# A change to a kernel

A Trainium2 kernel in raw Bass. Each change is traced through the code before it is run; then its result is given, and at the end why.

## The inputs

From the reference program:

~~~python
D_MODEL = 1024
BATCH = 1
SEQ = 256
DEPTH = 1
POOL_WINDOWS = (2, 4, 8, 16)
POOL_GROUPS = 4
POOL_GROUP_DIM = 128
POOL_WIDTH = POOL_GROUPS * POOL_GROUP_DIM
ATTN_HEADS = 8
ATTN_HEAD_DIM = 128
ATTN_WIDTH = ATTN_HEADS * ATTN_HEAD_DIM
KV_DIM = ATTN_HEAD_DIM
IDX_HEADS = 4
IDX_DIM = 64
TOPK_MAX = 256
Q_BLOCK = 128
N_BUCKETS = 32
MAX_DISTANCE = 128
N_MEM = 256
MEM_HEADS = 4
MEM_HEAD_DIM = 128
MEM_WIDTH = MEM_HEADS * MEM_HEAD_DIM
D_FF = -(-8 * D_MODEL // (3 * 256)) * 256
EPS = 1e-6
IN_SPLITS = (POOL_WIDTH, ATTN_WIDTH, KV_DIM, KV_DIM, IDX_HEADS * IDX_DIM, IDX_DIM, IDX_HEADS, D_MODEL, D_MODEL)
IN_WIDTH = sum(IN_SPLITS)
DEPTH_2 = 2
N_A_LAYERS = DEPTH_2 // 2
N_B_LAYERS = DEPTH_2 - N_A_LAYERS
DN_ALPHA = (2.0 * DEPTH_2) ** 0.25
DN_BETA = (8.0 * DEPTH_2) ** -0.25
LN_EPS = 1e-5
FFN_DIM = int(math.ceil(8 * D_MODEL / 3 / 256)) * 256
SGU_HIDDEN = 4 * D_MODEL
SGU_HALF = SGU_HIDDEN // 2
SGU_GROUPS = 8
SGU_GROUP_DIM = SGU_HALF // SGU_GROUPS
def setup_inputs(seed=0):
    out = dict(first_inputs(seed))
    for name, value in second_inputs(seed + 1).items():
        if name != "x":
            out[name + "_2"] = value
    return out
def setup_inputs(seed=0):
    import zlib
    import numpy as np
    out = dict(_drawn_inputs(seed))
    spreads = {}
    factors = {'norm_mix_post': 3.62,
     'pool_scale': 3.472,
     'norm_mem_pre': 4.209,
     'norm_mem_kv': 2.9,
     'norm_mem_post': 4.056,
     'norm_ffn_pre': 3.812,
     'norm_ffn_post': 16.072,
     'rel_table_2': 4.115,
     'sgu_ln_g_2': 8.0,
     'sgu_ln_b_2': 51.23,
     'sgu_b_s_2': 4.786,
     'cmp_b1_2': 24.293}
    for name, (base, spread) in spreads.items():
        noise = np.random.default_rng([zlib.crc32(name.encode()), seed]).standard_normal(out[name].shape)
        drawn = base * np.exp(spread * noise) if base else spread * noise
        out[name] = jnp.asarray(drawn.astype(out[name].dtype))
    for name, factor in factors.items():
        out[name] = (out[name] * factor).astype(out[name].dtype)
    return out
~~~

## The kernel

This version passes the check below. Parts that the changes do not touch are left out, as marked.

~~~python
from contextlib import ExitStack
import numpy as np
import concourse.bass as bass
from concourse import mybir
F32 = mybir.dt.float32
F32R = mybir.dt.float32r
I32 = mybir.dt.int32
ALU = mybir.AluOpType
ACT = mybir.ActivationFunctionType
AX_X = mybir.AxisListType.X
P = 128
D = 1024
S = 256
KD = D // P
DFF = 2816
FC = 256
FSTEPS = DFF // FC
HEADS1, HEADS2 = 8, 16
NCMP = 15
# ... lines 20 to 28 left out
K_ID, K_HOT, K_TRI, K_ICNT, K_BLK, K_CMASK, K_REV, K_END = 0, 128, 640, 896, 960, 964, 996, 1124
# ... lines 30 to 45 left out
    for tb in range(2):
# ... lines 47 to 49 left out
def build(nc, A, out):
    ctx = ExitStack()
    with ctx:
        def sb(name, shape, dt=F32):
            return ctx.enter_context(nc.sbuf_tensor(name, shape, dt))
        def sem(name):
            return ctx.enter_context(nc.semaphore(name))
# ... lines 57 to 61 left out
        st_hi = sb("st_hi", [P, 16, S], F32R)
# ... lines 63 to 65 left out
        silu = sb("silu", [P, 2, FC])
        hidden = sb("hidden", [P, 2, FC])
        res = sb("res", [P, 2, D])
        tmp = sb("tmp", [P, 2, D])
        gb = sb("gb", [P, 2, D])
        con = sb("con", [P, K_END])
        vec = sb("vec", [P, V_END])
        table = sb("table", [P, P])
        sumsq = sb("sumsq", [P, 14])
        stats = sb("stats", [P, 2, 24])
        mv = sb("mv", [P, 2, 2])
# ... lines 77 to 88 stand in the diff
        reverse = con[:, K_REV:K_REV + P]
        def carve(start, *dims):
            n = int(np.prod(dims))
            a = big[:, start:start + n]
            if len(dims) == 2:
                return a.rearrange("p (a b) -> p a b", b=dims[1])
            if len(dims) == 3:
                return a.rearrange("p (a b c) -> p a b c", b=dims[1], c=dims[2])
            if len(dims) == 4:
                return a.rearrange("p (a b c d) -> p a b c d", b=dims[1], c=dims[2], d=dims[3])
            return a
        def view(ap, *dims):
            return bass.AP(ap.tensor, ap.offset, [list(ap.ap[0])] + [list(d) for d in dims])
# ... lines 102 to 131 left out
        bias2 = carve(0, HEADS2, S)
        shifted2 = carve(4096, HEADS2, S)
        q2 = carve(4096, HEADS2 // 2, S)
        k2 = carve(6144, 4, 2, S)
        probT2 = carve(8192, 2, 512)
        v2 = carve(9216, 2, 2, S)
# ... lines 138 to 146 stand in the diff
        cmp_gr = carve(13216, 2, 4, P)
        cmp_w2 = carve(14240, 2, 2, P)
        cmp_x = carve(14752, 2, 256)
        tmpf = tmp[:, :, :].rearrange("p a b -> p (a b)")
        cmp_p = tmpf[:, 0:1024].rearrange("p (x n) -> p x n", n=32)
        cmp_pT = tmpf[:, 1024:2048].rearrange("p (g t) -> p g t", g=4)
# ... lines 153 to 168 left out
        w_used = sem("w_used")
        bank_full = [sem(f"bank_full{b}") for b in range(8)]
        bank_read = [sem(f"bank_read{b}") for b in range(8)]
        hi_rounded = sem("hi_rounded")
# ... lines 173 to 183 left out
        exp_ready = sem("exp_ready")
        prob_ready = sem("prob_ready")
# ... lines 186 to 190 left out
        cmp_f_ready = sem("cmp_f_ready")
        cmp_gr_ready = sem("cmp_gr_ready")
# ... lines 193 to 199 stand in the diff
        pool_step = sem("pool_step")
        out_stored = sem("out_stored")
        unit_loads = []
        unit_len = []
        first = {}
# ... lines 205 to 208 left out
        def unit(w, k0, kt, c0, cols):
# ... lines 210 to 215 left out
        def columns_256(name, w, c0, n):
            first[name] = len(unit_loads)
            for j in range(n):
                unit(w, 0, KD, c0 + 256 * j, 256)
# ... lines 220 to 258 left out
        columns_256("v2", KV, 768, 1)
        columns_256("v2w", KV, 1280, 1)
        for slot in range(2):
            columns_256(("cin", slot), KV, 256 * slot, 1)
            first["cw1", slot] = len(unit_loads)
            for k0 in (0, 8):
                unit(A["cmp_w1_2"][slot], k0, 8, 0, 256)
# ... lines 266 to 274 stand in the diff
        GU = A["w_gate_up"]
        SWIGLU = [(GU[:, 0:DFF], GU[:, DFF:2 * DFF], A["w_down"])]
        for a, b in ((0, 0), (0, 1), (1, 0), (1, 1)):
            SWIGLU.append((A["ffn_w1_2"][a, b], A["ffn_w3_2"][a, b], A["ffn_w2_2"][a, b]))
        def at(base, i=0):
            return base + RING * i, base % RING, base // RING + i
        use = {}
# ... lines 282 to 286 left out
        def plan(key, bank, split=False, times=1, unit=None):
            use[key] = (bank, fills[bank])
            fills[bank] += times
            if unit is None:
                signal[key] = (bank_full[bank], signals[bank] + 1)
                signals[bank] += times
            else:
                signal[key] = (w_used, unit + 1)
            if split:
                plan_split(key, times)
        def plan_split(key, times=1):
# ... lines 298 to 303 left out
        def plan_st(name, tiles=KD):
# ... lines 305 to 389 left out
        plan("kc", 5)
        plan(("cg", 1), 0, unit=first["cw1", 1] + 1)
        plan_ffn(3)
        plan("k2", 4, unit=first["k2"])
# ... lines 394 to 414 stand in the diff
        plan_ffn(4)
        def bank(key):
            return ps[:, use[key][0], :]
        def full(key, i=0):
            s, n = signal[key]
            return s, n + i
        def read(key, i=0):
            b, n = use[key]
            return bank_read[b], n + 1 + i
        def is_full(key):
            return bank_full[use[key][0]], 1
        def is_read(key):
            return bank_read[use[key][0]], 1
# ... lines 428 to 452 left out
        ATT0 = {"self": 0, "mem": HEADS1, "nsa": HEADS1 + 4}
        block = ctx.enter_context(nc.Block())
        @block.sync
        def _(sp):
            for tb in range(2):
                sp.dma_start(res[:, tb, :], A["x"][0, tb * P:tb * P + P, :]).then_inc(x_loaded[tb], 16)
            sp.dma_start(ident, A["shape_consts"][:, K_ID:K_ID + P]).then_inc(ident_loaded, 16)
# ... lines 460 to 508 left out
        def _(pe):
            def room(key):
                b, n = use[key]
                if n:
                    pe.wait_ge(bank_read[b], n)
# ... lines 514 to 522 left out
            def features(u, tiles, k0=0, st=None):
                w = weights(u, KD, unit_len[u] // KD)
                for t, (c, o) in enumerate(tiles):
                    for k in range(KD):
                        if st is not None and t == 0 and k % 4 == 0:
                            wait_st(st, k // 4)
                        mm = product(o, [x[:, k, c:c + P] for x in w], [x[:, k0 + k, :] for x in (st_hi, st_lo)],
                                     k == 0, k == KD - 1)
                return mm
# ... lines 532 to 553 left out
            def wait_st(name, q):
                for tb in range(2):
                    pe.wait_ge(*read(("st", name, tb, q)))
# ... lines 557 to 646 left out
            def feature_pairs(name, n, k0=0, st=None):
                for j in range(n):
                    key = (name, j)
                    room(key)
                    features(first[name] + j, [(0, bank(key)[:, 0:S]), (P, bank(key)[:, S:2 * S])],
                             k0, st if j == 0 else None).then_inc(w_used, 1)
# ... lines 653 to 678 left out
            for t in range(HEADS1 + 3):
                h = t
                if h < HEADS1:
# ... lines 682 to 685 left out
                    L = bank(("L1", h))
# ... lines 687 to 690 left out
                if 0 <= h < HEADS1:
                    room(("T1", h))
                    pe.wait_ge(prob_ready, ATT0["self"] + h + 1)
                    T, pr = bank(("T1", h)), prob1[:, h % 3, :]
# ... lines 695 to 698 left out
                if 0 <= h < HEADS1:
                    room(("O1", h))
                    pe.wait_ge(*read(("T1", h)))
                    O, pT = bank(("O1", h)), probT1[:, h % 2, :]
# ... lines 703 to 879 left out
            def cmp_in(slot):
                key = ("cin", slot)
                room(key)
                features(first["cin", slot], [(0, bank(key)[:, 0:S]), (P, bank(key)[:, S:2 * S])]).then_inc(w_used, 1)
            def cmp_hidden(slot):
# ... lines 885 to 889 left out
                for half in range(2):
# ... lines 891 to 894 left out
                    mm.then_inc(w_used, 1)
            def cmp_turn(slot):
# ... lines 897 to 902 left out
                mm.then_inc(*is_full(key))
# ... lines 904 to 917 left out
            mm.then_inc(*is_full("kc"))
            cmp_hidden(1)
            swiglu(3)
            def keys2(name):
                room(name)
                features(first[name], [(0, bank(name)[:, 0:S]), (P, bank(name)[:, S:2 * S])]).then_inc(w_used, 1)
            keys2("k2")
            cmp_turn(1)
# ... lines 926 to 950 stand in the diff
                for f in range(2):
                    mm = pe.matmul(bank("vc")[:, g * 64:g * 64 + 64], cmp_gr[:, f, g, :],
                                   cmp_w2[:, 1, f, 0:64], start=f == 0, stop=f == 1)
            mm.then_inc(*is_full("vc"))
            pe.wait_ge(*read("g2"))
            room("g2T")
            for tb in range(2):
# ... lines 958 to 1031 stand in the diff
            chunked(first["o2"], 2, KD, lambda c, tb: ("y", "nsa", tb, c), tail=True, waits=heads2,
                    ahead=lambda: turn_st("ln4", res, 0, 0))
            swiglu(4, "ln4", res)
        @block.scalar
        def _(act):
            nxt = [0]
            chain = [0]
            def link(ins):
                chain[0] += 1
                ins.then_inc(act_step, 1)
                act.wait_ge(act_step, chain[0])
            def split(u, s, q, n=UNIT):
                act.wait_ge(raw_loaded[s], 32 * (q + 1))
                if not isinstance(u, int) or u >= RING:
                    act.wait_ge(w_used, u - 2)
                act.copy(whi[:, s, 0:n], raw[:, s, 0:n]).then_inc(whi_ready, 1)
            def upto(u):
                while nxt[0] <= min(u, UNITS - 1):
                    n = nxt[0]
                    split(*at(n), unit_len[n])
                    nxt[0] += 1
            def beside(u):
                upto(u + 2)
            def st_out(name, tb, tiles=KD, k0=0):
                for q in range(tiles // 4):
                    key = ("st", name, tb, q)
                    act.wait_ge(*full(key))
                    act.copy(st_hi[:, k0 + 4 * q:k0 + 4 * q + 4, tb * P:tb * P + P],
                             bank(key).rearrange("p (k t) -> p k t", k=4)).then_inc(hi_rounded, 1)
            def square(name, src, tb, junk):
                c = SQ[name, tb]
                act.activation(junk, src, ACT.Square, accum_out=sumsq[:, c:c + 1]).then_inc(sumsq_ready, 1)
# ... lines 1064 to 1132 left out
            for t in range(HEADS1 + 4):
# ... lines 1134 to 1137 left out
                if t < HEADS1:
                    b = t % 3
                    act.wait_ge(max_ready, ATT0["self"] + t + 1)
                    act.activation(prob1[:, b, 0:P], prob1[:, b, 0:P], ACT.Exp, bias=negmax[:, b, 0:1],
                                   accum_out=rowsum[:, b, 0:1])
                    act.activation(prob1[:, b, P:384], prob1[:, b, P:384], ACT.Exp, bias=negmax[:, b, 1:2],
                                   accum_out=rowsum[:, b, 1:2]).then_inc(exp_ready, 1)
# ... lines 1145 to 1315 left out
            def kv_out(name):
                br = int(name[-1] == "w")
                act.wait_ge(*full(name))
                act.copy(v2[:, :, br, :], bank(name).rearrange("p (a b) -> p a b", a=2)).then_inc(*is_read(name))
            def keys_out(name):
                br = int(name[-1] == "w")
                act.wait_ge(*full(name))
                for x in range(2):
                    for y in range(2):
                        mm = act.copy(k2[64 * x:64 * x + 64, y::2, br, :],
                                      bank(name)[64 * y:64 * y + 64, :].rearrange("p (a b) -> p a b", a=2))
                        if (x, y) != (1, 1):
                            link(mm)
                mm.then_inc(*is_read(name))
# ... lines 1330 to 1342 left out
            def cmp_round(slot):
                act.wait_ge(cmp_f_ready, 2 * slot + 1)
                fh = st_hi[:, 8:12, :].rearrange("p a b -> p (a b)")[:, 0:960]
                act.copy(fh, cmp_f[:, :, :].rearrange("p a b -> p (a b)")).then_inc(hi_rounded, 1)
            def cmp_hidden(slot):
                key = ("cg", slot)
                act.wait_ge(*full(key))
                act.copy(cmp_x[0:60, slot, :], bank(key)[0:60, 0:256]).then_inc(*is_read(key))
# ... lines 1351 to 1372 left out
            for j in range(4, 8):
                bias_out(("rev2", j), bias2[:, 2 * j:2 * j + 2, :])
            act.wait_ge(*full("kc"))
            act.copy(kc[:, :, :].rearrange("p a b -> p (a b)"), bank("kc")[:, 0:P]).then_inc(*is_read("kc"))
            beside(first["cw1", 1])
            beside(first["cw1", 1] + 1)
            cmp_hidden(1)
# ... lines 1380 to 1436 stand in the diff
            swiglu(4, "ln4")
        @block.vector
        def _(dve):
            nxt = [0]
            chain = [0]
            def link(ins):
                chain[0] += 1
                ins.then_inc(dve_step, 1)
                dve.wait_ge(dve_step, chain[0])
            def split(u, s, q, n=UNIT):
# ... lines 1447 to 1449 left out
                dve.tensor_tensor(wlo[:, s, 0:n], raw[:, s, 0:n], whi[:, s, 0:n].bitcast(F32),
                                  ALU.subtract).then_inc(wlo_ready, 1)
            def upto(u):
                while nxt[0] <= min(u, UNITS - 1):
                    n = nxt[0]
                    if n not in BY_POOL:
                        split(*at(n), unit_len[n])
                    nxt[0] += 1
            def beside(u):
                upto(u + 2)
            def st_out(name, tb, tiles=KD, k0=0, part=None):
                for q in range(tiles // 4):
# ... lines 1462 to 1464 left out
                    dve.wait_ge(hi_rounded, split_no[key] + 1)
                    hi, lo = (x[:, k0 + 4 * q:k0 + 4 * q + 4, tb * P:tb * P + P] for x in (st_hi, st_lo))
                    dve.tensor_tensor(lo, bank(key).rearrange("p (k t) -> p k t", k=4), hi.bitcast(F32),
                                      ALU.subtract).then_inc(*is_read(key))
# ... lines 1469 to 1474 left out
            def pre_norm(name, src, dst, tb):
                dve.wait_ge(gb_loaded[1], GB1[name])
                y = root(name, tb)
                for (h, a), (_, o) in zip(halves(src, tb), halves(dst, tb)):
                    dve.scalar_tensor_tensor(o, a, y, gb[:, 1, 512 * h:512 * h + 512], ALU.mult,
                                             ALU.mult).then_inc(xn_ready, 1)
            def post_norm_rms(n, name, tb):
                dve.wait_ge(gb_loaded[0], GB0[n])
                y = root(name, tb)
                for h, t in halves(tmp, tb):
                    key = ("y", n, tb, h)
                    dve.scalar_tensor_tensor(t, bank(key), y, gb[:, 0, 512 * h:512 * h + 512], ALU.mult,
                                             ALU.mult).then_inc(*is_read(key))
# ... lines 1488 to 1612 left out
            for t in range(HEADS1 + 4):
                if t < HEADS1:
                    b = t % 3
                    dve.wait_ge(*full(("L1", t)))
                    L = bank(("L1", t))
# ... lines 1618 to 1709 left out
            def swiglu(n):
# ... lines 1711 to 1716 left out
                def hidden_last(tb):
                    key = ("hid_last", n, tb)
                    dve.wait_ge(hi_rounded, split_no[key] + 1)
                    hi, lo = (x[:, 8:10, tb * P:tb * P + P] for x in (st_hi, st_lo))
# ... lines 1721 to 1782 left out
            def um_low(n):
                j = SGU_ORDER[n]
                dve.wait_ge(um_rounded, n + 1)
                hi, lo = (x[:, 2 * j:2 * j + 2, :] for x in (st_hi, st_lo))
# ... lines 1787 to 1823 left out
            def cmp_in(slot):
# ... lines 1825 to 1827 left out
                dve.tensor_tensor(view(cmp_f[:, 0, 0:1], (60, 16), (15, 4), (1, 15)),
                                  view(e[:, 0, 0:1], (1, 16), (P, 4), (8, 15)),
                                  view(pe_vec, (1, 16), (0, 4), (0, 15)), ALU.add).then_inc(cmp_f_ready, 1)
                fh, fl = (x[:, 8:12, :].rearrange("p a b -> p (a b)")[:, 0:960] for x in (st_hi, st_lo))
                dve.wait_ge(hi_rounded, split_no["cf", slot] + 1)
                dve.tensor_tensor(fl, cmp_f[:, :, :].rearrange("p a b -> p (a b)"), fh.bitcast(F32),
                                  ALU.subtract).then_inc(cmp_f_ready, 1)
# ... lines 1835 to 1846 left out
            beside(first["k2"])
            st_out("ln3", 0, k0=8)
            st_out("ln3", 1, k0=8)
            beside(first["k2w"])
            for j in range(4, 8):
                dve.wait_ge(*read(("rev2", j)))
# ... lines 1853 to 1920 stand in the diff
            for tb in range(2):
                sum_out("nsa", tb, 0, False)
            upto(first["ffn", 4])
            post_norm_ln("nsa", "ln4", False, early=True)
# ... lines 1925 to 1927 left out
        def _(pool):
            chain = [0]
            def link(ins):
                chain[0] += 1
                ins.then_inc(pool_step, 1)
                pool.wait_ge(pool_step, chain[0])
# ... lines 1934 to 1945 left out
            def split(u):
# ... lines 1947 to 1950 left out
                pool.tensor_tensor(wlo[:, s, 0:n], raw[:, s, 0:n], whi[:, s, 0:n].bitcast(F32),
                                   ALU.subtract).then_inc(wlo_ready, 1)
# ... lines 1953 to 1963 left out
            pool.dma_start(table[0:32, HEADS1:HEADS1 + HEADS2], A["rel_table_2"]).then_inc(table_loaded, 16)
# ... lines 1965 to 2044 left out
            pool.dma_start(shifted2[:, :, :], bass.AP(bias_rows, HEADS1 * 512,
                                                      [[1, P], [512, HEADS2], [1, S]])).then_inc(bias2_loaded, 16)
# ... lines 2047 to 2052 left out
            pool.memset(cmp_g[:, :, :, :], 0.0).then_inc(zeros_ready, 1)
            layer_norm(("ffn", 2), first["v2"])
            load_norm(3)
# ... lines 2056 to 2081 stand in the diff
            load_norm(5)
            for tb in range(2):
                var_root(("ffn", 4), tb)
_MATRICES = ["x", "mem", "norm_mix_pre", "norm_mem_kv", "norm_mem_pre", "norm_ffn_pre", "norm_mix_post", "w_in", "pool_w", "w_proj_pool", "w_proj_attn", "rel_bias_table",
             "w_out", "norm_mem_post", "w_q_mem", "w_kv_mem", "w_o_mem", "norm_ffn_post", "w_gate_up", "w_down",
             "rel_table_2", "ln_g_2", "ln_b_2", "ffn_w1_2", "ffn_w3_2", "ffn_w2_2", "sgu_w_in_2", "sgu_ln_g_2",
             "sgu_ln_b_2", "sgu_w_s_2", "sgu_w_out_2", "kv_w_2", "cmp_w1_2", "cmp_w2_2", "nsa_w_qg_2", "nsa_w_o_2"]
def _columns(v):
    return np.ascontiguousarray(np.asarray(v).reshape(-1, P).T)
def kernel(**inputs):
# ... lines 2092 to 2095 left out
    parts = [_columns(inputs["pool_scale"])]
# ... lines 2097 to 2101 left out
    A = {name: nc.dram_tensor(f"in_{name}", a.shape, mybir.dt.from_np(a.dtype), kind="ExternalInput").ap()
         for name, a in arrays.items()}
# ... lines 2104 to 2107 left out
~~~

## The check

Each version is built for the chip and then run in the instruction-level simulator with its race detector on. The run must end, and the outputs must be finite and agree with the reference within bounds. A version can fail by a data race, a semaphore race, a deadlock, NaN or inf, wrong values, a read of memory that it has not written, or a refusal by the build. The simulator fills memory that was never written with NaN and refuses most reads of bytes that still belong to an earlier tile. The race detector takes semaphore waits and drains, with what follows from them, as order. Queue order serves between TensorE's matmuls and transposes, except in the row-tile case below; on another engine it does not order a compute instruction's write after an earlier compute instruction's read, whatever the distance. It also counts as data races, when nothing orders them, two engines on one PSUM bank and 32-partition quadrant, reads included; two matmuls from different row tiles of one tiling mode into one bank and quadrant; and two Pool instructions in which different Q7 cores both read or both write the same 16 partitions, the cores being counted from each operand's start partition. A wait on an engine's compute instruction covers its earlier compute instructions. Most reads of SBUF or PSUM bytes last written under another tensor's name are refused, padding included.

## Change 1, to the kernel above

~~~diff
--- before.py
+++ after.py
@@ -77,12 +77,12 @@
         meansq = sb("meansq", [P, 48])
         rstd = sb("rstd", [P, 48])
         top8 = sb("top8", [P, 8])
-        rowmax = sb("rowmax", [P, 4, 4])
+        rowmax = sb("rowmax", [P, 6, 4])
         negmax = sb("negmax", [P, 3, 4])
-        rowsum = sb("rowsum", [P, 4, 4])
-        factor = sb("factor", [P, 4, 4])
+        rowsum = sb("rowsum", [P, 6, 4])
+        factor = sb("factor", [P, 6, 4])
         cmp_stat = sb("cmp_stat", [P, 3, 32])
-        big = sb("big", [P, 16000])
+        big = sb("big", [P, 16384])
         ps = ctx.enter_context(nc.psum_tensor("ps", [P, 8, 512], F32))
         bias_rows = nc.dram_tensor("bias_rows", [P, 512], F32)
         ident = con[:, K_ID:K_ID + P]
@@ -138,9 +138,9 @@
         kc = carve(10240, 4, 32)
         vc = carve(10368, 4, 4, 64)
         gate2 = carve(11392, 2, 48)
-        prob2 = carve(11488, 4, 768)
-        probT2b = carve(14560, 2, 256)
-        gateT2 = carve(15072, S)
+        prob2 = carve(11488, 6, 768)
+        probT2b = hidden
+        gateT2 = silu[:, 0, :]
         cmp_e = carve(11488, 4, P)
         cmp_f = carve(12000, 16, 60)
         cmp_g = carve(12960, 2, 4, 32)
@@ -193,7 +193,8 @@
         cmp_exp_in = sem("cmp_exp_in")
         cmp_exp_out = sem("cmp_exp_out")
         cmp_sum_ready = sem("cmp_sum_ready")
-        sums_inverted = sem("sums_inverted")
+        factor_ready = sem("factor_ready")
+        prob_end_ready = sem("prob_end_ready")
         cmp_p_ready = sem("cmp_p_ready")
         act_step = sem("act_step")
         dve_step = sem("dve_step")
@@ -266,9 +267,9 @@
         swiglu_units(3)
         columns_256("k2", KV, 512, 1)
         columns_256("k2w", KV, 1024, 1)
-        columns_256("q2", A["nsa_w_qg_2"][0], 0, 4)
         first["g2"] = len(unit_loads)
         unit(A["nsa_w_qg_2"][0], 0, KD, D, 48)
+        columns_256("q2", A["nsa_w_qg_2"][0], 0, 4)
         chunks_512("o2", A["nsa_w_o_2"][0], 0, 2, KD)
         swiglu_units(4)
         UNITS = len(unit_loads)
@@ -394,21 +395,25 @@
         plan(("cgT", 1), 6)
         plan("k2w", 5, unit=first["k2w"])
         plan_st("ln3")
+        plan("g2", 0, unit=first["g2"])
+        plan("vc", 7)
+        plan("g2T", 6)
         for j in range(4):
-            plan(("q2", j), j, unit=first["q2"] + j)
-        plan(("Lc", 0), 5)
-        plan(("Lc", 1), 7)
-        plan("g2", 4, unit=first["g2"])
-        plan("vc", 6)
-        plan("g2T", 4)
+            plan(("q2", j), 3, unit=first["q2"] + j)
+        plan(("Lc", 0, 0), 4)
+        plan(("Lc", 0, 1), 5)
         plan(("Tc", 0), 6)
-        plan(("Tc", 1), 7)
-        for h in range(HEADS2):
-            plan(("L2", h, 0), 2 * (h % 2))
-            plan(("L2", h, 1), 2 * (h % 2) + 1)
-            plan(("T2", h), 6 + h % 2)
+        plan(("Lc", 1, 0), 3)
+        plan(("Tc", 1), 3)
         for i in range(HEADS2 // 2):
+            plan(("L2a", i), 0)
+            plan(("L2", 2 * i), 1)
+            plan(("L2", 2 * i + 1), 2)
+            plan(("T2", 2 * i), 6)
+            plan(("T2", 2 * i + 1), 7)
             plan(("T2b", i), 5)
+            if i == 0:
+                plan(("Lc", 1, 1), 5)
             plan(("O2", i), 4, split=True)
         plan_y("nsa", first["o2"], 2)
         plan_st("ln4")
@@ -926,25 +931,103 @@
             keys2("k2w")
             for tb in range(2):
                 transpose_st("ln3", res, tb)
-            feature_pairs("q2", 4, 8, st="ln3")
-            for j in range(4):
-                pe.wait_ge(*read(("q2", j)))
-            for y in range(2):
-                room(("Lc", y))
-            for h in range(HEADS2):
-                g, j, r = h // 4, h % 4, 64 * (h % 2)
-                for tb in range(2):
-                    c = ((g * 2 + tb) * 2 + j // 2) * 16
-                    mm = pe.matmul(bank(("Lc", h % 2))[:, c:c + 16], q2[r:r + 64, h // 2, tb * P:tb * P + P],
-                                   kc[r:r + 64, g, 0:16], start=True, stop=True)
-                if h >= HEADS2 - 2:
-                    mm.then_inc(*is_full(("Lc", h % 2)))
             room("g2")
             w = weights(first["g2"], KD, 48)
             for k in range(KD):
+                if k % 4 == 0:
+                    wait_st("ln3", k // 4)
                 mm = product(bank("g2")[0:48, 0:S], [x[:, k, :] for x in w], [x[:, 8 + k, :] for x in (st_hi, st_lo)],
                              k == 0, k == KD - 1)
             mm.then_inc(w_used, 1)
+            def queries(j, parts=(0, 1)):
+                key = ("q2", j)
+                if 0 in parts:
+                    room(key)
+                mm = features(first["q2"] + j, [(P * x, bank(key)[:, S * x:S * x + S]) for x in parts], 8)
+                if 1 in parts:
+                    mm.then_inc(w_used, 1)
+            def scores2(i):
+                for h in ((2 * i,) if i % 2 == 0 else ()):
+                    pe.wait_ge(*read(("q2", h // 4)))
+                room(("L2a", i))
+                for tb, y in ((0, 0), (1, 1), (1, 0), (0, 1)):
+                    h, n, r = 2 * i + y, P * (tb + 1), 64 * y
+                    if tb:
+                        room(("L2", h))
+                        o = bank(("L2", h))
+                    else:
+                        o = bank(("L2a", i))[:, S * y:S * y + S]
+                    mm = pe.matmul(o.rearrange("p (a b) -> p a b", a=2), q2[r:r + 64, i, tb * P:tb * P + P],
+                                   k2[r:r + 64, i // 2, :, 0:n], start=True, stop=True)
+                    if tb:
+                        mm.then_inc(*is_full(("L2", h)))
+                mm.then_inc(*is_full(("L2a", i)))
+            def cmp_scores(a):
+                for j in (2 * a, 2 * a + 1):
+                    pe.wait_ge(*read(("q2", j)))
+                for y in range(2):
+                    room(("Lc", a, y))
+                for h in range(8 * a, 8 * a + 8):
+                    g, j, r = h // 4, h % 4, 64 * (h % 2)
+                    key = ("Lc", a, h % 2)
+                    for tb in range(2):
+                        c = (((g % 2) * 2 + tb) * 2 + j // 2) * 16
+                        mm = pe.matmul(bank(key)[:, c:c + 16], q2[r:r + 64, h // 2, tb * P:tb * P + P],
+                                       kc[r:r + 64, g, 0:16], start=True, stop=True)
+                    if h % 8 >= 6:
+                        mm.then_inc(*is_full(key))
+            def cmp_turn_p(a):
+                pe.wait_ge(cmp_p_ready, a + 1)
+                room(("Tc", a))
+                for g in (2 * a, 2 * a + 1):
+                    for tb in range(2):
+                        c = ((g % 2) * 2 + tb) * P
+                        x = (g * 2 + tb) * 4
+                        mm = pe.transpose(bank(("Tc", a))[:, c:c + P],
+                                          cmp_p[:, x:x + 4, :].rearrange("p a b -> p (a b)"), ident)
+                mm.then_inc(*is_full(("Tc", a)))
+            def turn2(i):
+                for h in (2 * i, 2 * i + 1):
+                    pe.wait_ge(prob_ready, ATT0["nsa"] + h + 1)
+                    pe.wait_ge(prob_end_ready, h + 1)
+                    pr = prob2[:, h % 6, :]
+                    room(("T2", h))
+                    T = bank(("T2", h))
+                    for br in range(2):
+                        pe.transpose(T[:, 2 * br * P:2 * br * P + P], pr[:, br * P:br * P + P], ident)
+                        mm = pe.transpose(T[:, (2 * br + 1) * P:(2 * br + 2) * P], pr[:, S + br * S:S + br * S + P],
+                                          ident)
+                    mm.then_inc(*is_full(("T2", h)))
+                key = ("T2b", i)
+                room(key)
+                for h in (2 * i, 2 * i + 1):
+                    pr = prob2[:, h % 6, :]
+                    T = bank(key)[:, S * (h % 2):S * (h % 2) + S]
+                    for br in range(2):
+                        mm = pe.transpose(T[:, br * P:br * P + P], pr[:, S + br * S + P:S + br * S + S], ident)
+                mm.then_inc(*is_full(key))
+            def values2(i):
+                key, g = ("O2", i), i // 2
+                room(key)
+                if i % 4 == 0:
+                    pe.wait_ge(*read("vc"))
+                    pe.wait_ge(*read(("Tc", i // 4)))
+                O = [bank(key)[64 * y:64 * y + 64, :] for y in range(2)]
+                for y in range(2):
+                    pe.matmul(O[y][:, 0:S], vc[:, g, (2 * i + y) % 4, :], cmp_pT[:, g, :], start=True, stop=False)
+                for h in (2 * i, 2 * i + 1):
+                    pe.wait_ge(*read(("T2", h)))
+                for br in range(2):
+                    for y in range(2):
+                        pe.matmul(O[y][:, 0:S], v2[:, 0, br, g * 64:g * 64 + 64],
+                                  probT2[:, y, br * S:br * S + S], start=False, stop=False)
+                pe.wait_ge(*read(("T2b", i)))
+                for br in range(2):
+                    for y in range(2):
+                        mm = pe.matmul(O[y][:, P:S], v2[:, 1, br, g * 64:g * 64 + 64], probT2b[:, y, br * P:br * P + P],
+                                       start=False, stop=br == 1)
+                mm.then_inc(*is_full(key))
+            queries(0)
             pe.wait_ge(cmp_gr_ready, 1)
             room("vc")
             for g in range(4):
@@ -958,74 +1041,28 @@
                 mm = pe.transpose(bank("g2T")[:, 48 * tb:48 * tb + 48], gateT2[0:48, tb * P:tb * P + P],
                                   ident[0:48, 0:48])
             mm.then_inc(*is_full("g2T"))
-            def scores2(i):
-                for tb in range(2):
-                    n = P * (tb + 1)
-                    for h in (2 * i, 2 * i + 1):
-                        key, r = ("L2", h, tb), 64 * (h % 2)
-                        room(key)
-                        pe.matmul(bank(key)[:, 0:2 * n].rearrange("p (a b) -> p a b", a=2),
-                                  q2[r:r + 64, i, tb * P:tb * P + P], k2[r:r + 64, i // 2, :, 0:n], start=True,
-                                  stop=True).then_inc(*is_full(key))
-            def turn2(h):
-                pe.wait_ge(prob_ready, ATT0["nsa"] + h + 1)
-                pr = prob2[:, h % 4, :]
-                room(("T2", h))
-                T = bank(("T2", h))
-                for br in range(2):
-                    pe.transpose(T[:, 2 * br * P:2 * br * P + P], pr[:, br * P:br * P + P], ident)
-                    mm = pe.transpose(T[:, (2 * br + 1) * P:(2 * br + 2) * P], pr[:, S + br * S:S + br * S + P], ident)
-                mm.then_inc(*is_full(("T2", h)))
-                key = ("T2b", h // 2)
-                if h % 2 == 0:
-                    room(key)
-                T = bank(key)[:, S * (h % 2):S * (h % 2) + S]
-                for br in range(2):
-                    mm = pe.transpose(T[:, br * P:br * P + P], pr[:, S + br * S + P:S + br * S + S], ident)
-                if h % 2:
-                    mm.then_inc(*is_full(key))
-            def values2(i):
-                key, g = ("O2", i), i // 2
-                room(key)
-                for h in (2 * i, 2 * i + 1):
-                    pe.wait_ge(*read(("T2", h)))
-                pe.wait_ge(*read(("T2b", i)))
-                O = [bank(key)[64 * y:64 * y + 64, :] for y in range(2)]
-                for y in range(2):
-                    pe.matmul(O[y][:, 0:S], vc[:, g, (2 * i + y) % 4, :], cmp_pT[:, g, :], start=True, stop=False)
-                for br in range(2):
-                    for y in range(2):
-                        pe.matmul(O[y][:, P:S], v2[:, 1, br, g * 64:g * 64 + 64], probT2b[:, y, br * P:br * P + P],
-                                  start=False, stop=False)
-                for br in range(2):
-                    for y in range(2):
-                        mm = pe.matmul(O[y][:, 0:S], v2[:, 0, br, g * 64:g * 64 + 64],
-                                       probT2[:, y, br * S:br * S + S], start=False, stop=br == 1)
-                mm.then_inc(*is_full(key))
             pe.wait_ge(*read("k2"))
             pe.wait_ge(*read("k2w"))
             scores2(0)
+            queries(1)
+            cmp_scores(0)
             scores2(1)
-            pe.wait_ge(cmp_p_ready, 1)
-            for q in range(2):
-                room(("Tc", q))
-                for g in (2 * q, 2 * q + 1):
-                    for tb in range(2):
-                        c = ((g % 2) * 2 + tb) * P
-                        x = (g * 2 + tb) * 4
-                        mm = pe.transpose(bank(("Tc", q))[:, c:c + P],
-                                          cmp_p[:, x:x + 4, :].rearrange("p a b -> p (a b)"), ident)
-                mm.then_inc(*is_full(("Tc", q)))
-            for i in range(HEADS2 // 2):
-                turn2(2 * i)
-                turn2(2 * i + 1)
-                if i + 2 < HEADS2 // 2:
-                    scores2(i + 2)
-                if i == 0:
-                    pe.wait_ge(*read("vc"))
-                    pe.wait_ge(*read(("Tc", 0)))
-                    pe.wait_ge(*read(("Tc", 1)))
+            queries(2)
+            scores2(2)
+            cmp_turn_p(0)
+            turn2(0)
+            queries(3, (0,))
+            scores2(3)
+            queries(3, (1,))
+            values2(0)
+            cmp_scores(1)
+            for i in range(1, HEADS2 // 2):
+                turn2(i)
+                if i + 3 < HEADS2 // 2:
+                    scores2(i + 3)
                 values2(i)
+                if i == 3:
+                    cmp_turn_p(1)
             def heads2(q):
                 for j in range(4 * q + 2, 4 * q + 4):
                     pe.wait_ge(*read(("O2", j)))
@@ -1380,57 +1417,81 @@
             swiglu(3)
             warm_up(ACT.Gelu)
             beside(first["k2"])
+            keys_out("k2")
             cmp_gelu(1)
             beside(first["k2w"])
             st_out("ln3", 0, k0=8)
             st_out("ln3", 1, k0=8)
+            keys_out("k2w")
             warm_up(ACT.Sigmoid)
-            for j in range(4):
-                beside(first["q2"] + j)
+            def queries_out(j):
                 act.wait_ge(*full(("q2", j)))
                 act.mul(q2[:, 2 * j:2 * j + 2, :].rearrange("p a b -> p (a b)"), bank(("q2", j)),
                         0.125).then_inc(*is_read(("q2", j)))
-                if j < 2:
-                    keys_out(("k2", "k2w")[j])
+            def exp2(i):
+                def part(h, x):
+                    b = h % 6
+                    lo = (0, P, S, 2 * S)[x]
+                    n = (P, P, S, S)[x]
+                    return act.activation(prob2[:, b, lo:lo + n], prob2[:, b, lo:lo + n], ACT.Exp,
+                                          bias=rowmax[:, b, x:x + 1], scale=-1.0, accum_out=rowsum[:, b, x:x + 1])
+                for h in (2 * i + 1, 2 * i):
+                    act.wait_ge(*read(("L2", h)))
+                    for x in (2, 3):
+                        part(h, x)
+                act.wait_ge(*read(("L2a", i)))
+                for h in (2 * i, 2 * i + 1):
+                    part(h, 0)
+                    part(h, 1).then_inc(exp_ready, 1)
+            def cmp_exp(a):
+                x = cmp_p[:, 16 * a:16 * a + 16, 0:16]
+                act.wait_ge(cmp_exp_in, a + 1)
+                act.activation(x, x, ACT.Exp).then_inc(cmp_exp_out, 1)
+            def cmp_turned(a):
+                act.wait_ge(*full(("Tc", a)))
+                act.copy(cmp_pT[:, 2 * a:2 * a + 2, :].rearrange("p a b -> p (a b)"),
+                         bank(("Tc", a))).then_inc(*is_read(("Tc", a)))
+            def turned2(i):
+                for h in (2 * i, 2 * i + 1):
+                    act.wait_ge(*full(("T2", h)))
+                    act.copy(probT2[:, h % 2, :], bank(("T2", h))).then_inc(*is_read(("T2", h)))
+            def heads_out(i):
+                act.wait_ge(*full(("O2", i)))
+                act.copy(st_hi[:, i, :], bank(("O2", i))[:, 0:S]).then_inc(hi_rounded, 1)
             beside(first["g2"])
             act.wait_ge(*full("g2"))
             act.copy(gateT2[0:48, :], bank("g2")[0:48, 0:S]).then_inc(*is_read("g2"))
+            beside(first["q2"])
+            queries_out(0)
             act.wait_ge(*full("g2T"))
             act.activation(gate2[:, :, :].rearrange("p a b -> p (a b)"), bank("g2T")[:, 0:96],
                            ACT.Sigmoid).then_inc(*is_read("g2T"))
             warm_up(ACT.Exp)
-            act.wait_ge(cmp_exp_in, 1)
-            act.activation(cmp_p[:, :, 0:16], cmp_p[:, :, 0:16], ACT.Exp).then_inc(cmp_exp_out, 1)
-            def exp2(h):
-                b = h % 4
-                for tb in range(2):
-                    act.wait_ge(*read(("L2", h, tb)))
-                for x in range(4):
-                    lo = (0, P, S, 2 * S)[x]
-                    n = (P, P, S, S)[x]
-                    mm = act.activation(prob2[:, b, lo:lo + n], prob2[:, b, lo:lo + n], ACT.Exp,
-                                        bias=rowmax[:, b, x:x + 1], scale=-1.0, accum_out=rowsum[:, b, x:x + 1])
-                mm.then_inc(exp_ready, 1)
-            def heads_out(i):
-                act.wait_ge(*full(("O2", i)))
-                act.copy(st_hi[:, i, :], bank(("O2", i))[:, 0:S]).then_inc(hi_rounded, 1)
+            beside(first["q2"] + 1)
             exp2(0)
+            queries_out(1)
+            cmp_exp(0)
             exp2(1)
-            for q in range(2):
-                act.wait_ge(*full(("Tc", q)))
-                act.copy(cmp_pT[:, 2 * q:2 * q + 2, :].rearrange("p a b -> p (a b)"),
-                         bank(("Tc", q))).then_inc(*is_read(("Tc", q)))
+            upto(first["o2"])
+            queries_out(2)
+            cmp_turned(0)
             exp2(2)
+            turned2(0)
+            queries_out(3)
             exp2(3)
-            for i in range(HEADS2 // 2):
-                if i:
-                    heads_out(i - 1)
-                for h in (2 * i, 2 * i + 1):
-                    act.wait_ge(*full(("T2", h)))
-                    act.copy(probT2[:, h % 2, :], bank(("T2", h))).then_inc(*is_read(("T2", h)))
-                for h in (2 * i + 4, 2 * i + 5):
-                    if h < HEADS2:
-                        exp2(h)
+            for i in range(1, HEADS2 // 2):
+                heads_out(i - 1)
+                if i == 4:
+                    cmp_turned(1)
+                turned2(i)
+                if i + 3 < HEADS2 // 2:
+                    exp2(i + 3)
+                if i == 1:
+                    cmp_exp(1)
+                if i + 3 == HEADS2 // 2:
+                    upto(first["o2"] + 1)
+                if i + 2 == HEADS2 // 2:
+                    upto(first["o2"] + 2)
             heads_out(HEADS2 // 2 - 1)
             for k in range(4):
                 beside(first["o2"] + k)
@@ -1853,68 +1914,101 @@
             flat = cmp_p[:, :, :]
             link(dve.memset(flat[:, :, 0:16], BIG_NEG))
             link(dve.memset(flat[:, :, 16:32], 0.0))
-            for j in range(4):
-                beside(first["q2"] + j)
             beside(first["g2"])
-            for y in range(2):
-                dve.wait_ge(*full(("Lc", y)))
-                for tb in range(2):
-                    n, c0 = ((7, P + 31), (NCMP, 31))[tb]
-                    mm = dve.tensor_tensor(view(flat[:, 4 * tb + y, 0:1], (256, 4), (64, 2), (1, n)),
-                                           view(bank(("Lc", y))[:, 32 * tb:32 * tb + 1], (64, 4), (16, 2), (1, n)),
-                                           view(bias2[:, y, c0:c0 + 1], (4 * S, 4), (2 * S, 2), (16, n)), ALU.add)
-                    if tb == 0:
-                        link(mm)
-                mm.then_inc(*is_read(("Lc", y)))
-                dve.wait_ge(*read(("Lc", y)))
-            link(dve.tensor_reduce(cmp_stat[:, 0, :], flat[:, :, 0:16], AX_X, ALU.max))
-            dve.tensor_tensor(flat[:, :, 0:16], flat[:, :, 0:16], view(cmp_stat[:, 0, 0:1], (1, 32), (0, 16)),
-                              ALU.subtract).then_inc(cmp_exp_in, 1)
+            beside(first["q2"])
             dve.wait_ge(*full("vc"))
             for j in range(4):
                 mm = dve.tensor_scalar(vc[:, :, j, :], bank("vc")[:, 0:256].rearrange("p (g d) -> p g d", g=4),
                                        con[:, K_BLK + j:K_BLK + j + 1], None, ALU.mult)
             mm.then_inc(*is_read("vc"))
             def max2(i):
-                if i >= 2:
-                    dve.wait_ge(*full(("T2b", i - 2)))
-                for tb in range(2):
-                    n = P * (tb + 1)
-                    for h in (2 * i, 2 * i + 1):
-                        b = h % 4
-                        dve.wait_ge(*full(("L2", h, tb)))
-                        L = bank(("L2", h, tb))
-                        for br in range(2):
-                            lo = S * tb + n * br
-                            mm = dve.tensor_tensor_reduce(prob2[:, b, lo:lo + n], L[:, n * br:n * br + n],
-                                                          bias2[:, h, S - n:S], -1.0, 3e38, ALU.add, ALU.min,
-                                                          rowmax[:, b, 2 * tb + br:2 * tb + br + 1])
-                        mm.then_inc(*is_read(("L2", h, tb)))
+                if i >= 3:
+                    dve.wait_ge(*full(("T2b", i - 3)))
+                def part(h, tb, L):
+                    b, n = h % 6, P * (tb + 1)
+                    for br in range(2):
+                        lo = S * tb + n * br
+                        mm = dve.tensor_tensor_reduce(prob2[:, b, lo:lo + n], L[:, n * br:n * br + n],
+                                                      bias2[:, h, S - n:S], -1.0, 3e38, ALU.add, ALU.min,
+                                                      rowmax[:, b, 2 * tb + br:2 * tb + br + 1])
+                    return mm
+                for h in (2 * i + 1, 2 * i):
+                    dve.wait_ge(*full(("L2", h)))
+                    part(h, 1, bank(("L2", h))).then_inc(*is_read(("L2", h)))
+                dve.wait_ge(*full(("L2a", i)))
+                part(2 * i, 0, bank(("L2a", i))[:, 0:S])
+                part(2 * i + 1, 0, bank(("L2a", i))[:, S:2 * S]).then_inc(*is_read(("L2a", i)))
             def heads_out(i):
                 key = ("O2", i)
                 dve.wait_ge(hi_rounded, split_no[key] + 1)
                 dve.tensor_tensor(st_lo[:, i, :], bank(key)[:, 0:S], st_hi[:, i, :].bitcast(F32),
                                   ALU.subtract).then_inc(*is_read(key))
-            dve.wait_ge(cmp_exp_out, 1)
-            link(dve.tensor_reduce(cmp_stat[:, 1, :], flat[:, :, 0:16], AX_X, ALU.add))
-            dve.reciprocal(cmp_stat[:, 2, :], cmp_stat[:, 1, :]).then_inc(cmp_sum_ready, 1)
-            def invert(i):
+            def cmp_in_exp(a):
+                part = flat[:, 16 * a:16 * a + 16, 0:16]
+                for y in range(2):
+                    key = ("Lc", a, y)
+                    dve.wait_ge(*full(key))
+                    for tb in range(2):
+                        n, c0 = ((7, P + 31), (NCMP, 31))[tb]
+                        mm = dve.tensor_tensor(view(flat[:, 16 * a + 4 * tb + y, 0:1], (256, 2), (64, 2), (1, n)),
+                                               view(bank(key)[:, 32 * tb:32 * tb + 1], (64, 2), (16, 2), (1, n)),
+                                               view(bias2[:, 8 * a + y, c0:c0 + 1], (4 * S, 2), (2 * S, 2), (16, n)),
+                                               ALU.add)
+                        if tb == 0:
+                            link(mm)
+                    mm.then_inc(*is_read(key))
+                    dve.wait_ge(*read(key))
+                link(dve.tensor_reduce(cmp_stat[:, 0, 16 * a:16 * a + 16], part, AX_X, ALU.max))
+                dve.tensor_tensor(part, part, view(cmp_stat[:, 0, 16 * a:16 * a + 1], (1, 16), (0, 16)),
+                                  ALU.subtract).then_inc(cmp_exp_in, 1)
+            def cmp_sum(a):
+                dve.wait_ge(cmp_exp_out, a + 1)
+                x = slice(16 * a, 16 * a + 16)
+                link(dve.tensor_reduce(cmp_stat[:, 1, x], flat[:, x, 0:16], AX_X, ALU.add))
+                dve.reciprocal(cmp_stat[:, 2, x], cmp_stat[:, 1, x]).then_inc(cmp_sum_ready, 1)
+            def factors2(i):
                 for h in (2 * i, 2 * i + 1):
+                    b = h % 6
                     dve.wait_ge(exp_ready, HEADS1 + h + 1)
-                    dve.reciprocal(factor[:, h % 4, :], rowsum[:, h % 4, :]).then_inc(sums_inverted, 1)
-            max2(0)
-            max2(1)
-            invert(0)
-            for i in range(HEADS2 // 2):
-                if i + 1 < HEADS2 // 2:
-                    invert(i + 1)
-                if i:
-                    heads_out(i - 1)
+                    if h == 0:
+                        dve.wait_ge(*read("g2T"))
+                    link(dve.reciprocal(factor[:, b, :], rowsum[:, b, :]))
+                    fac = factor[:, b, :].rearrange("p (a c) -> p a c", a=2)
+                    dve.tensor_tensor(fac, fac, gate2[:, :, 3 * h + 1:3 * h + 3], ALU.mult).then_inc(factor_ready, 1)
+                    dve.wait_ge(factor_ready, h + 1)
+                    seg = prob2[:, b, 2 * S:3 * S]
+                    dve.tensor_scalar(seg, seg, factor[:, b, 3:4], None, ALU.mult).then_inc(prob_end_ready, 1)
+            def turned2(i):
                 dve.wait_ge(*full(("T2b", i)))
                 dve.tensor_copy(probT2b[:, :, :].rearrange("p a b -> p (a b)"),
                                 bank(("T2b", i))).then_inc(*is_read(("T2b", i)))
+            max2(0)
+            beside(first["q2"] + 1)
+            factors2(0)
+            cmp_in_exp(0)
+            max2(1)
+            cmp_sum(0)
+            factors2(1)
+            max2(2)
+            upto(first["o2"])
+            turned2(0)
+            factors2(2)
+            max2(3)
+            for i in range(1, HEADS2 // 2):
+                turned2(i)
+                if i + 3 < HEADS2 // 2:
+                    max2(i + 3)
+                if i == 1:
+                    cmp_in_exp(1)
+                if i == 2:
+                    cmp_sum(1)
+                heads_out(i - 1)
                 if i + 2 < HEADS2 // 2:
-                    max2(i + 2)
+                    factors2(i + 2)
+                if i + 3 == HEADS2 // 2:
+                    upto(first["o2"] + 1)
+                if i + 2 == HEADS2 // 2:
+                    upto(first["o2"] + 2)
             heads_out(HEADS2 // 2 - 1)
             beside(first["o2"])
             beside(first["o2"] + 1)
@@ -2056,26 +2150,29 @@
             layer_norm(("ffn", 3), first["k2"])
             load_norm(4)
             flat = cmp_p[:, :, :]
-            pool.wait_ge(cmp_sum_ready, 1)
-            pool.wait_ge(*read("g2T"))
-            fac = view(cmp_stat[:, 2, 0:1], (8, 4), (4, 2), (1, 4))
-            link(pool.tensor_tensor(fac, fac, view(gate2[:, 0, 0:1], (12, 4), (48, 2), (3, 4)), ALU.mult))
-            link(pool.tensor_tensor(flat[:, :, 0:16], flat[:, :, 0:16], view(cmp_stat[:, 2, 0:1], (1, 32), (0, 16)),
-                                    ALU.mult))
-            for tb in range(2):
-                part = view(flat[:, 4 * tb, 0:1], (256, 4), (32, 4), (1, 16))
-                mm = pool.tensor_tensor(part, part, view(con[:, K_CMASK + 16 * tb:K_CMASK + 16 * tb + 1], (0, 4), (0, 4),
-                                                         (1, 16)), ALU.mult)
-                if tb == 0:
-                    link(mm)
-            mm.then_inc(cmp_p_ready, 1)
+            def cmp_weights(a):
+                pool.wait_ge(cmp_sum_ready, a + 1)
+                if a == 0:
+                    pool.wait_ge(*read("g2T"))
+                part = flat[:, 16 * a:16 * a + 16, 0:16]
+                fac = view(cmp_stat[:, 2, 16 * a:16 * a + 1], (8, 2), (4, 2), (1, 4))
+                link(pool.tensor_tensor(fac, fac, view(gate2[:, 0, 24 * a:24 * a + 1], (12, 2), (48, 2), (3, 4)),
+                                        ALU.mult))
+                link(pool.tensor_tensor(part, part, view(cmp_stat[:, 2, 16 * a:16 * a + 1], (1, 16), (0, 16)), ALU.mult))
+                for tb in range(2):
+                    part = view(flat[:, 16 * a + 4 * tb, 0:1], (256, 2), (32, 4), (1, 16))
+                    mm = pool.tensor_tensor(part, part, view(con[:, K_CMASK + 16 * tb:K_CMASK + 16 * tb + 1], (0, 2),
+                                                             (0, 4), (1, 16)), ALU.mult)
+                    if tb == 0:
+                        link(mm)
+                mm.then_inc(cmp_p_ready, 1)
             for h in range(HEADS2):
-                b = h % 4
-                pool.wait_ge(sums_inverted, h + 1)
-                fac = factor[:, b, :].rearrange("p (a c) -> p a c", a=2)
-                link(pool.tensor_tensor(fac, fac, gate2[:, :, 3 * h + 1:3 * h + 3], ALU.mult))
-                for x in range(4):
-                    seg = prob2[:, b, (0, P, S, 2 * S)[x]:(P, S, 2 * S, 3 * S)[x]]
+                b = h % 6
+                if h in (2, 8):
+                    cmp_weights(h // 8)
+                pool.wait_ge(factor_ready, h + 1)
+                for x in range(3):
+                    seg = prob2[:, b, (0, P, S)[x]:(P, S, 2 * S)[x]]
                     mm = pool.tensor_scalar(seg, seg, factor[:, b, x:x + 1], None, ALU.mult)
                 mm.then_inc(prob_ready, 1)
             layer_norm("nsa", first["ffn", 4])
~~~

### Trace

**Step 1. The hunks in order.**
- Buffers: `rowmax`, `rowsum`, `factor` go from 4 to 6 slots; `big` from 16000 to 16384 columns.
- Carves: `prob2` goes to 6 slots of 768 columns from 11488; `probT2b` becomes `hidden`; `gateT2` becomes `silu[:, 0, :]`.
- Semaphores: `sums_inverted` goes; `factor_ready` and `prob_end_ready` come.
- Units: `g2` loads before `q2`.
- Plan: new banks. L2a on 0, L2 on 1 and 2, `q2` and `Lc(1,0)` and `Tc1` on 3, `Lc(0,0)` and O2 on 4, `Lc(0,1)`, T2b and `Lc(1,1)` on 5, T2 on 6 and 7.
- PE: `queries`, `scores2`, `cmp_scores`, `cmp_turn_p`, `turn2`, `values2` in a new order.
- ACT: new `exp2`, `cmp_exp`, `turned2` and their order.
- DVE: `max2`, `cmp_in_exp`, `factors2`, `turned2` and their order.
- Pool: `cmp_weights(a)` in two halves, and three segments per head instead of four.

**Step 2. Carves.** `prob2` ends at 11488 + 6·768 = 16096, below 16384. Slots 2 to 4 cover 13024 to 15328, over `cmp_gr` (13216), `cmp_w2` (14240) and `cmp_x` (14752 to 15264). Could `max2` overwrite these while PE reads them? The last printed PE reads are the `vc` matmuls, and DVE passes `dve.wait_ge(*full("vc"))` before `max2(0)`. That wait covers the earlier PE turns too. `hidden` is [P, 2, 256], the shape `probT2b` had. `silu[:, 0, :]` has 256 columns, which `gateT2` needs. Growth is about 1.6 KiB per partition; the total cannot be formed from the printed lines.

**Step 3. Weight units.** `w_used` grows in unit order, and PE consumes g2, q2 0, 1, 2, 3. `queries(3, (0,))` does not increment and `queries(3, (1,))` does, so each unit counts once. ACT `upto(first["o2"])` waits for `w_used` ≥ o2 − 2, which means q2 unit 1 is done; PE finishes it before `scores2(1)`. No stall comes from there.

**Step 4. Slot reuse.** `max2(3)` rewrites slots 0 and 1. Its `dve.wait_ge(*full(("T2b", i - 3)))` follows PE's waits on `prob_ready` and `prob_end_ready`, so the Pool and DVE accesses of pair 0 are behind it. `rowsum` slots are rewritten by ACT only after L2 reads that follow `factors2(0)` on DVE. `gate2` is read on DVE after `dve.wait_ge(*read("g2T"))`. The in-place `factor` product is linked behind the reciprocal, and `factor_ready` is awaited before `factor[:, b, 3:4]` is read. These accesses hold.

**Step 5. L2a and row tiles.** `scores2` issues (tb, y) = (0,0), (1,1), (1,0), (0,1). The first and last write bank 0 from `q2[0:64]` and `q2[64:128]`, two row tiles, over the same quadrants, with no semaphore between. Is this a race? The check says queue order does not serve between two matmuls from different row tiles of one tiling mode into one bank and quadrant. The Trainium skill's PSUM page says TensorE writes from different row tiles may not access one bank at the same time. Two matmuls stand between, and (1,0) shares row tile 0 with (0,0); the TensorE page says matmuls start in program order. Whether the detector derives an order from that is not printed. This remains a strong suspicion, not a certainty.

**Step 6. First trips of the pipeline.** PE runs g2, `queries(0)`, vc, g2T, `scores2(0)`. DVE runs `max2(0)`, ACT `exp2(0)`, DVE `factors2(0)`. PE `queries(1)` needs `q2` 0 read, and `cmp_scores(0)` needs `queries_out(1)`, which ACT issues after `exp2(0)`. Then `cmp_in_exp(0)`, `max2(1)`, `exp2(1)`, `scores2(2)`, `max2(2)` follow. Pool handles heads 0 and 1, then `cmp_weights(0)`; PE does `cmp_turn_p(0)`; ACT `cmp_turned(0)` frees bank 6 for T2(0). T2b(0) takes bank 5 after `cmp_in_exp(0)` has read `Lc(0,1)`. DVE `turned2(0)` empties it. PE `values2(0)` runs with O2(0) on bank 4, freed by `Lc(0,0)`. All of this proceeds.

**Step 7. Bank 5 after that.** The plan order is `plan(("Lc", 0, 1), 5)`, then in the loop `plan(("T2b", i), 5)`, and `if i == 0: plan(("Lc", 1, 1), 5)`. Let `Lc(0,1)` have fill x. Then T2b(0) has x+1, `Lc(1,1)` x+2, T2b(1) x+3. `room` does `pe.wait_ge(bank_read[b], n)` with n the fill number, so `room(("T2b", 1))` needs `bank_read[5]` ≥ x+3, which includes the read of `Lc(1,1)`.

PE issues `cmp_scores(1)` after `values2(0)`. Its `room(("Lc", 1, 1))` needs x+2, met by `turned2(0)`. Its q2 reads come from `queries_out(2)` and `queries_out(3)`. So `Lc(1,1)` fills. PE then enters the loop with i = 1 and `turn2(1)`.

Who reads `Lc(1,1)`? Only `cmp_in_exp(1)` on DVE, with `mm.then_inc(*is_read(key))`. Where does it stand? The DVE loop at i = 1 is `turned2(1)`, `max2(4)`, then `if i == 1: cmp_in_exp(1)`. `turned2(1)` starts with `dve.wait_ge(*full(("T2b", i)))`, that is T2b(1).

PE signals T2b(1) only at the end of `turn2(1)`, after `room(key)` for ("T2b", 1). At that moment `bank_read[5]` is x+2: `Lc(0,1)` and T2b(0) are read, `Lc(1,1)` is not. PE therefore waits for x+3, which DVE would post in `cmp_in_exp(1)`, while DVE waits in `turned2(1)` for PE's T2b(1).

**Step 8. Can another instruction break the cycle?** The other printed increments of `bank_read[5]` are for T2b, by DVE `turned2`, and for `Lc(·,1)`, by `cmp_in_exp`. ACT does not touch bank 5 here. `max2(4)`, also ahead of `cmp_in_exp(1)`, needs `scores2(4)`, which PE issues after `turn2(1)`; that is a second closing of the same cycle. DVE's queue is in order, so `cmp_in_exp(1)` cannot move ahead. The hang holds on every schedule.

**Step 9. Remaining places.** `Lc(1,0)` and `Tc1` on bank 3 come after `q2` 3 in both plan and PE order. Pool's `cmp_weights(1)` at h = 8 would need `cmp_sum(1)`, which DVE never reaches. ACT in `turned2(1)` gets T2(2) and T2(3), then waits in `exp2(4)` for `max2(4)`. Every engine stops.

**Step 10. Weighing.** The bank 5 cycle between PE `room(("T2b", 1))` and DVE `turned2(1)` is certain from the printed lines. The L2a row-tile pair of step 5 is earlier in the program but depends on how the detector treats in-order starts. The forecast is that the run does not end: a deadlock, with a data race on bank 0 as the second possibility.

Verdict before the run: it deadlocks (chance of passing: 3 in 100).

### Result

The version failed with a data race.

~~~text
PsumBankConflict: PSUM bank conflict (core 0): PE WRITE(ps) and the earlier PE WRITE(ps) both use PSUM bank 0, partitions 0-31, and nothing orders them: the earlier instruction is PE instruction #6110 and engine PE is only synchronized with PE instructions through #6099. PSUM collision: two Tensor Engine matmuls from different row tiles (stationary operands at SBUF partitions 0 and 64, tiling mode 64x128) write the same PSUM bank quadrant (partitions 0-127 and 0-127) without ordering. The PE array runs different row tiles of one tiling mode concurrently; on trn2 this is NRT error 1004 (PSUM_COLLISION) at 4 or more fp32 columns per matmul and silently wrong sums at 1-2 columns.
Prior Instruction I-5296 :  PE Matmult wait:S[bank_read0]>=25 out=[dt.float32@ps_set:[[4096, 128], [1, 256]]] in=[dt.float32@big_set+6144:[[16384, 64], [256, 2], [1, 128]], dt.float32@big_set+4096:[[16384, 64], [1, 128]]] start_tensor_calc=True stop_tensor_calc=True tile_size=(64, 128) tile_position=(0, 0) 
Current Instruction I-5301 :  PE Matmult out=[dt.float32@ps_set+256:[[4096, 128], [1, 256]]] in=[dt.float32@big_set+1054720:[[16384, 64], [256, 2], [1, 128]], dt.float32@big_set+1052672:[[16384, 64], [1, 128]]] start_tensor_calc=True stop_tensor_calc=True tile_size=(64, 128) tile_position=(64, 0)  update:S[bank_full0]++1
~~~

## Trying a fix

Step 5: I-5296 is `(0, 0)`, row tile 0; I-5301 is `(0, 1)`, row tile 64, both on bank 0; PE #6110 is unordered beyond #6099. A PE wait for `("L2", 2 * i)` covers it. Step 7's bank 5 cycle needs `cmp_in_exp(1)` before `turned2(1)`.

~~~diff
--- before.py
+++ after.py
@@ -958,4 +958,6 @@
                     else:
                         o = bank(("L2a", i))[:, S * y:S * y + S]
+                        if y:
+                            pe.wait_ge(*full(("L2", 2 * i)))
                     mm = pe.matmul(o.rearrange("p (a b) -> p a b", a=2), q2[r:r + 64, i, tb * P:tb * P + P],
                                    k2[r:r + 64, i // 2, :, 0:n], start=True, stop=True)
@@ -1995,10 +1997,9 @@
             factors2(2)
             max2(3)
+            cmp_in_exp(1)
             for i in range(1, HEADS2 // 2):
                 turned2(i)
                 if i + 3 < HEADS2 // 2:
                     max2(i + 3)
-                if i == 1:
-                    cmp_in_exp(1)
                 if i == 2:
                     cmp_sum(1)
~~~

The awaited matmul `(1, 0)` follows `(0, 0)` on PE, so its completion orders the first bank 0 write before `(0, 1)`. The early `cmp_in_exp(1)` needs only `cmp_scores(1)`, whose inputs are all posted earlier, and it frees bank 5 for T2b(1). No count, semaphore or buffer is added. The risk left is an aliasing or ordering fault in the rest of the change, behind the first stop, resting partly on left-out lines. Chance of passing: 80 in 100.

The patched version passed the check.

The run confirms that the two hunks together clear the reported race and let the run end; it tested neither alone, and the patched version was not run on a chip. The patch cures the race. It waits on `(1, 0)` where `(0, 0)` would suffice, so `(0, 1)` can no longer overlap the two matmuls between. Moving `cmp_in_exp(1)` forward takes it off its place behind `max2(4)`. No other printed place needs mending.

## Why change 1 failed

The deciding rule stands in the check and the message: queue order does not serve between two matmuls from different row tiles of one tiling mode into one PSUM bank and quadrant. The Trainium skill's page on PSUM agrees, leaving that synchronization to software.

A chip raises error 1004 when such writes overlap at 4 or more columns. Whether these two would overlap there, with two 512-column matmuls between them, one on each row tile, was not run.

In the kernel before the change each head had its own banks, `2 * (h % 2)` and the next, so the row tiles of a pair never shared one.

The second fault has its own rule: where a bank's fills are planned in one order, the engine that empties it must not wait for a later fill before it reads an earlier one. `Lc(1,1)` is planned before T2b(1), so its read must stand before `turned2(1)` in DVE's in-order queue.

The trace in hindsight. Step 5 found the pair, then left it open: "Whether the detector derives an order from that is not printed." The check prints it: queue order serves "except in the row-tile case below", and two matmuls from different row tiles of one tiling mode into one bank and quadrant count as a data race when nothing orders them. Starting in program order does not make the first matmul complete before the last one starts.

Step 10 then ranked the race below the deadlock as uncertain, though `scores2(0)` comes before `turn2(1)`; the race is certain and met first.

The deadlock of steps 7 and 8 holds against the printed code. Step 8's list of printed increments of `bank_read[5]` leaves out ACT's for `kc` and `k2w`; both belong to fills before `Lc(0,1)`, are counted in x, and cannot break the cycle. It was not seen in a run, because the race stopped the version earlier. The patched version does not have it, since `cmp_in_exp(1)` now stands before the loop. ACT's `cmp_exp(1)` could stay where it was: it comes later and only waits for what DVE has by then posted.

To carry over. When a change puts two matmuls of one tiling mode into one PSUM bank and quadrant, check whether their operands start in different row tiles, here at partitions 0 and 64: if so they need a completion wait or an explicit drain between them, and queue order with other matmuls between does not serve.
